# A change to a kernel

A Trainium2 kernel in raw Bass. Each change is traced through the code before it is run; then its result is given, and at the end why.

## The inputs

From the reference program:

~~~python
D_MODEL = 1024
BATCH = 1
SEQ = 1024
DEPTH = 1
DEC_BATCH = 8
DEC_SEQ = 1
PAST_LEN = 8192
PAGE_SIZE = 128
MIX_WIDTH = D_MODEL
HEAD_DIM = 64
RWKV_WIDTH = MIX_WIDTH // 2
RWKV_HEADS = RWKV_WIDTH // HEAD_DIM
RWKV_DECAY_LORA = 64
RWKV_A_LORA = 64
RWKV_GATE_LORA = 128
RWKV_GN_EPS = 64e-5
SWA_WIDTH = MIX_WIDTH - RWKV_WIDTH
SWA_HEADS = SWA_WIDTH // HEAD_DIM
SWA_KV_HEADS = 2
SWA_GROUP = SWA_HEADS // SWA_KV_HEADS
WINDOW = 128
ROPE_THETA = 10000.0
ATTN_SCALE = HEAD_DIM ** -0.5
D_FF = 2816
CONV_WIDTH = 3
NORM_EPS = 1e-6
MASK_VALUE = -1e30
RWKV_SIZES = (RWKV_WIDTH, RWKV_WIDTH, RWKV_WIDTH, RWKV_DECAY_LORA, RWKV_A_LORA, RWKV_GATE_LORA)
RWKV_COLS = sum(RWKV_SIZES)
SWA_SIZES = (SWA_WIDTH, SWA_KV_HEADS * HEAD_DIM, SWA_KV_HEADS * HEAD_DIM)
PROJ_COLS = RWKV_COLS + sum(SWA_SIZES)
kernel_name = 'hymba_rwkv7_swa_sink_convffn_step'
~~~

The reference program's inputs, by name, type and shape:

~~~text
x_prompt: float32 [1, 1024, 1024]
x_sample: float32 [8, 1, 1024]
state_rwkv_wkv: float32 [1, 8, 8, 64, 64]
state_rwkv_shift: float32 [1, 8, 1792]
cache_swa_k: float32 [1, 8, 128, 2, 64]
cache_swa_v: float32 [1, 8, 128, 2, 64]
state_ffn_conv: float32 [1, 8, 2, 5632]
c_prompt: float32 [1, 1024]
c_sample: float32 [8, 1024]
w_ada: float32 [1, 1024, 6144]
b_ada: float32 [1, 6144]
norm_pre_mix: float32 [1, 1024]
norm_post_mix: float32 [1, 1024]
norm_pre_ffn: float32 [1, 1024]
norm_post_ffn: float32 [1, 1024]
w_in: float32 [1, 1024, 2560]
rwkv_mu: float32 [1, 1792]
rwkv_w0: float32 [1, 512]
rwkv_w_up: float32 [1, 64, 512]
rwkv_a0: float32 [1, 512]
rwkv_a_up: float32 [1, 64, 512]
rwkv_g_up: float32 [1, 128, 512]
rwkv_k_k: float32 [1, 512]
rwkv_k_a: float32 [1, 512]
rwkv_r_k: float32 [1, 8, 64]
rwkv_ln_w: float32 [1, 512]
rwkv_ln_b: float32 [1, 512]
swa_sinks: float32 [1, 8]
w_out: float32 [1, 1024, 1024]
ffn_w_up: float32 [1, 1024, 5632]
ffn_conv_w: float32 [1, 3, 5632]
ffn_conv_b: float32 [1, 5632]
ffn_w_down: float32 [1, 2816, 1024]
~~~

## The kernel

This version passes the check below. Parts that the changes do not touch are left out, as marked.

~~~python
from contextlib import ExitStack
import numpy as np
import concourse.bass as bass
from concourse import mybir
F32 = mybir.dt.float32
F32R = mybir.dt.float32r
U32 = mybir.dt.uint32
ALU = mybir.AluOpType
ACT = mybir.ActivationFunctionType
AX = mybir.AxisListType
P = 128
D = 1024
KD = D // P
T = 1024
NS = 8
N = T + NS
SL = N // 3
HD = 64
RW = 512
NJ = RW // P
RC = 14
PC = 20
FF = 2816
FC = FF // P
CW = 3
C = 64
NCH = T // C
NT = T // P
PW = N + 2
PO = 2
# ... lines 31 to 51 left out
def build_program(nc, io):
    ctx = ExitStack()
    with ctx:
# ... lines 55 to 78 left out
        (PT,), REM = place([("PT", [P, PC, PW], F32)], PT0)
        (xT,), _ = place([("xT", [P, KD, N], F32)], PT0 + 12 * PW * 4)
        (XS,), RING = place([("XS", [P, KD, 2, N], F32R)], REM)
        (raw, spl), TMP = place([("raw", [P, 4, D], F32), ("spl", [P, 2, 2, D], F32R)], RING)
# ... lines 83 to 91 left out
        (dif,), _ = place([("dif", [P, 2, N], F32)], TMP)
# ... lines 93 to 98 left out
        (Alpha, R, Aff, Beta, Tm, aTm, W1, bTm, NbT, Yc, kTm, TT, NkT, vTm, _, _, Ein, St) = (
            UNI[:, n] for n in range(NU))
# ... lines 101 to 111 left out
        sWKV = KB[:].rearrange("p u c -> p (u c)").rearrange("p (v k) -> p v k", k=HD)
        (MO, X2, sqs, sq2, rsC), at2 = place([
            ("MO", [P, KD, N], F32), ("X2", [P, KD, N], F32), ("sqs", [P, N], F32), ("sq2", [P, 2, N], F32),
            ("rsC", [P, N], F32)], PT0)
        assert at2 <= REM
        (acc, U, Z, G, act2, ftail, conv_st, sqF), at2 = place([
            ("acc", [P, KD, N], F32), ("U", [P, 2, N], F32), ("Z", [P, 2, N], F32), ("G", [P, N], F32),
            ("act2", [P, 2, 2, N], F32R), ("ftail", [P, 2 * FC, NS + 2], F32), ("conv_st", [P, 2, 2 * FC, NS], F32),
            ("sqF", [P, N], F32)], PT0)
        assert at2 <= REM
        (raw3, spl3), at2 = place([("raw3", [P, 3, D], F32), ("spl3", [P, 3, 2, D], F32R)], RING)
        (X1,), _ = place([("X1", [P, KD, N], F32)], REM)
# ... lines 124 to 131 left out
        ps = ctx.enter_context(nc.psum_tensor("ps", [P, 8, 512], F32))
# ... lines 133 to 139 left out
        def slices(ap):
            return ap.rearrange("p (s t) -> p s t", s=3)
        def three(bank_set):
            return ps[:, 3 * bank_set:3 * bank_set + 3, 0:SL]
# ... lines 144 to 151 left out
        ones, ident, bones = const("ones"), const("ident"), const("headsum")
        dve_step, act_step = sem("dve_step"), sem("act_step")
# ... lines 154 to 158 left out
        h_ready, h_hi, h_lo = sem("h_ready"), sem("h_hi"), sem("h_lo")
        w_hi, w_lo = sem("w_hi"), sem("w_lo")
        proj_ready, proj_out = sem("proj_ready"), sem("proj_out")
        S = {}
        LAST_LEVEL = len(LEVELS) - 1
        GROUPS = [("M", "aT"), ("MT", "NbT", "bT"), ("MkT", "NkT", "kT")]
# ... lines 165 to 167 left out
        FIRST_BANK = {0: (0, 2), 1: (4, 0), 2: (4, 0), len(GROUPS) - 4: (0, 2), len(GROUPS) - 3: (0, 2),
# ... lines 169 to 173 left out
        ON_ACT = {"aT", "bT", "kT", "W1", "H", "E", "O"} | {f"Y{n}" for n in range(len(LEVELS))}
        dve_steps = [x for x in STEPS if x not in ON_ACT]
        act_steps = [x for x in STEPS if x in ON_ACT]
        def evacuated(name, pair, half):
            order = act_steps if name in ON_ACT else dve_steps
            return s("unit_act" if name in ON_ACT else "unit_dve"), (pair * len(order) + order.index(name)) * 2 + half + 1
        def computed(name, pair, half):
            return s("unit_mm"), (pair * len(GROUPS) + GROUP_OF[name]) * 2 + half + 1
# ... lines 182 to 186 left out
        def banks_of(group, half):
            first = FIRST_BANK[group][half]
# ... lines 189 to 201 left out
        def overlapped(chain, prep):
            order = []
# ... lines 204 to 212 left out
        def s(name):
            if name not in S:
                S[name] = sem(name)
            return S[name]
# ... lines 217 to 220 left out
        def _(sp):
            def dma(dst, src, signal):
                return nc.sync.dma_start(dst, src).then_inc(signal, 16)
# ... lines 224 to 230 left out
            def load(tile, slot, used, count):
                sp.wait_ge(used, count)
# ... lines 233 to 243 left out
            sp.wait_ge(s("shift_saved"), 1)
# ... lines 245 to 247 left out
            sp.wait_ge(s("kvrow_ready"), 1)
            dma(io["o_ks"][:, P - 1, :], kvrow[:, 0, :], s("cache_out"))
            dma(io["o_vs"][:, P - 1, :], kvrow[:, 1, :], s("cache_out"))
            dma(io["o_kvp"], PT[:, 18:20, PW - NS - P:PW - NS], s("kvp_out"))
            sp.wait_ge(s("cache_out"), 64)
            dma(Kf[:], io["o_ks"].rearrange("b s d -> s b d"), s("cache_in"))
            dma(Vf[:], io["o_vs"].rearrange("b s d -> s b d"), s("cache_in"))
            with sp.Fori(0, (ADA_B - 4) // 4) as i:
                for j in range(4):
                    load(one(io["ada"], i * 4 + (ADA_A + 4 + j)), j, ada_used, i * 4 + (ADA_A + 1 + j))
# ... lines 258 to 269 stand in the diff
                dma(scr_o.rearrange("b h u v -> (b h) u v")[:, vh], Osm[64 * vh:64 * vh + 64], s("scro_out"))
            sp.wait_ge(s("scro_out"), 32)
            dma(OR[:], scr_o.rearrange("b h u v -> b (h u v)"), s("or_in"))
            sp.wait_ge(s("state_ready"), NJ * NCH)
            dma(io["o_wkvp"], WO[:], s("states_out"))
            sp.wait_ge(s("o_sample"), 1)
            sp.wait_ge(s("states_out"), 32)
            for n in range(4):
                dma(raw[:, n], io["w_out"][n], raw_in[n])
# ... lines 279 to 285 stand in the diff
                dma(x1_dram[:, k], X2[:, k], s("x1_out"))
            sp.wait_ge(w_lo, PC + KD)
            sp.wait_ge(s("out_ready"), KD)
            def tile(src, slot, count):
                if count is not None:
                    sp.wait_ge(s("w3_lo"), count)
                dma(raw3[:, slot], src, s(f"raw3_in{slot}"))
            for m, c in enumerate((0, FC, 1, FC + 1)):
                tile(io["up"][c], m % 3, None if m < 3 else m - 2)
            sp.wait_ge(s("h2_lo"), KD)
# ... lines 296 to 302 left out
            sp.wait_ge(s("x1_out"), 16 * KD)
            sp.wait_ge(s("ffn_mm"), JOBS - KD)
            dma(X1[:], x1_dram, s("x1_in"))
            sp.wait_ge(s("conv_done"), 2 * FC)
            dma(io["o_tail"], ftail[:], small_out)
            dma(io["o_prev"], conv_st[:, 1], small_out)
            for k in range(KD):
                sp.wait_ge(s("y_ready"), k + 1)
                dma(io["o_y"][:, k], acc[:, k], s("y_out"))
# ... lines 312 to 318 stand in the diff
                for k in range(KD):
                    pe.wait_ge(ready, k + 1)
                    for t in range(3):
                        mm = nc.tensor.matmul(ps[:, 3 + t, 0:SL], ones, square_of(k)[:, t * SL:(t + 1) * SL],
                                              start=(k == 0), stop=(k == KD - 1))
                    mm.then_inc(used, 1)
            def ada_tile(n, bank, loads):
                pe.wait_ge(raw_in[n % 4], loads * 16)
                for x in range(2):
                    k = n % 4 * 2 + x
                    mm = nc.tensor.matmul(ps[0:9, bank, :], cTs[:, k, :], raw[:, n % 4, x * 512:(x + 1) * 512],
                                          start=(k == 0), stop=(k == KD - 1))
                mm.then_inc(ada_used, 1)
            def ada_turn(g, bank, at):
                pe.wait_ge(s("ada_row"), g + 1)
                for i in range(4):
# ... lines 335 to 349 stand in the diff
                for x in range(4):
                    ada_tile(4 * g + x, 6 + g % 2, g + 1)
                if g == 0:
# ... lines 353 to 355 left out
                    ada_turn(g - 1, 0, (g - 1) * 36)
            ada_turn(ADA_A // 4 - 1, 0, ADA_A * 9 - 36)
            for n in range(4):
# ... lines 359 to 365 stand in the diff
                    pe.wait_ge(proj_out, i * 2 + (3 + j))
                    product(j, spl[:, j], XS[:]).then_inc(proj_ready, 1)
            pe.wait_ge(proj_out, PC)
# ... lines 369 to 410 left out
            def values(u):
                i, kv = u // 2, u % 2
                pe.wait_ge(s("probs_turned"), u + 1)
                if u >= 1:
                    pe.wait_ge(s("mixed"), u)
# ... lines 416 to 466 left out
            def by_head_sum(bank, src):
                for t in range(3):
                    mm = nc.tensor.matmul(ps[:, bank + t, 0:SL], bones, src[:, t * SL:(t + 1) * SL],
                                          start=True, stop=True)
                return mm
# ... lines 472 to 516 left out
            def chunks(j):
# ... lines 518 to 534 left out
                def both(name, half, stationary, moving):
                    group = GROUP_OF[name]
                    free_banks(group, half)
                    bank = banks_of(group, half)[0]
# ... lines 539 to 544 left out
                def wide(name, half, stationary, moving):
                    group = GROUP_OF[name]
                    free_banks(group, half)
                    n, first = len(GROUPS[group]), banks_of(group, half)[0]
# ... lines 549 to 567 left out
                for n in range(len(LEVELS)):
# ... lines 569 to 582 left out
                    for half in range(2):
                        pe.wait_ge(*evacuated(f"Y{n}", j, half))
# ... lines 585 to 587 left out
                for half in range(2):
                    pe.wait_ge(*evacuated(f"ZT{LAST_LEVEL}", j, half))
                    pe.wait_ge(s("t_first"), t_copies(j, LAST_LEVEL + 1, half))
                    pe.wait_ge(*evacuated("W1", j, half))
                    wide("G", half, TB, A_W1)
                for half in range(2):
                    pe.wait_ge(*evacuated("G", j, half))
                    wide("A", half, BB, B_NBT)
                for half in range(2):
                    pe.wait_ge(*evacuated("H", j, half))
# ... lines 598 to 620 left out
            for j in range(NJ + 1):
# ... lines 622 to 626 left out
                if j == NJ - 1:
                    pe.wait_ge(s("smp_ready"), NJ)
# ... lines 629 to 632 left out
                if j < NJ:
                    chain = chunks(j)
            pe.wait_ge(s("or_in"), 16)
            for j in range(NJ):
                mm = nc.tensor.transpose(ps[:, 5, j * NS:(j + 1) * NS], OR[:, j * P:(j + 1) * P], ident[0:NS, 0:NS])
            mm.then_inc(s("or_turns"), 1)
# ... lines 639 to 668 stand in the diff
                for name, count in waits:
                    pe.wait_ge(s(name), count)
                product(off % 2, spl3[:, (1 + x) % 3], XS[:]).then_inc(s("ffn_mm"), 1)
            def down(i, w3):
                pe.wait_ge(s("w3_lo"), w3)
                pe.wait_ge(s("g_lo"), i * 2)
                for k in range(KD):
# ... lines 676 to 680 left out
                    else:
                        pe.wait_ge(s("down_out"), i * 8 + (y - 10))
                    first = down_slot(i)
# ... lines 684 to 690 left out
                    mm.then_inc(s("ffn_mm"), 1)
            LAST = FC // 2
            def is_last(i):
                return isinstance(i, int) and i == LAST
            def up2(i):
                return i * 4 if is_last(i) else i * 4 + 1
            def down_slot(i):
# ... lines 698 to 709 stand in the diff
                up(i, 3, 9, i * 6 + 2, [("down_out", i * 8 - 1)])
# ... lines 711 to 721 stand in the diff
            def link(ins):
                mark[0] += 1
                ins.then_inc(act_step, 1)
                act.wait_ge(act_step, mark[0])
            def inverse_root(dst, src, bias, scale):
                link(nc.scalar.activation(dst, src, ACT.Ln, bias=bias, scale=scale))
                return nc.scalar.activation(dst, dst, ACT.Exp, scale=-0.5)
# ... lines 729 to 731 left out
            def ada_out(g, bank):
# ... lines 733 to 735 left out
                nc.scalar.activation(ada_row[:], ps[0:9, bank, :], ACT.Copy).then_inc(s("ada_row"), 1)
            for k in range(KD):
                if k >= 2:
                    act.wait_ge(sq_used, k - 1)
                nc.scalar.activation(sqA[k % 2], xT[:, k], ACT.Square).then_inc(sq_ready, 1)
            act.wait_ge(zeros_set, 1)
            act.wait_ge(sq_used, KD)
            inverse_root(slices(rs[:]), three(1), eps[:, 0:1], 1.0 / D).then_inc(std_ready, 1)
            for g in range(ADA_A // 4):
                ada_out(g, 6 + g % 2)
            def whi(slot2, slot4):
                nc.scalar.activation(spl[:, slot2, 0], raw[:, slot4], ACT.Copy).then_inc(w_hi, 1)
# ... lines 748 to 750 left out
            for k in range(KD):
                act.wait_ge(h_ready, k + 1)
                nc.scalar.activation(XS[:, k, 0], hA[k % 2], ACT.Copy).then_inc(h_hi, 1)
            def evac(n, bank_set):
                nc.scalar.activation(PT[:, bass.ds(n, 1), PO:PW].rearrange("p o (s t) -> p (o s) t", s=3),
                                     three(bank_set), ACT.Copy).then_inc(proj_out, 1)
            for n in range(2):
                act.wait_ge(proj_ready, n + 1)
# ... lines 759 to 761 left out
            with act.Fori(0, (PC - 4) // 4) as i:
                for j in range(4):
                    act.wait_ge(proj_ready, i * 4 + (3 + j))
# ... lines 765 to 767 left out
            for n in range(PC - 2, PC):
                act.wait_ge(proj_ready, n + 1)
                evac(n, n % 2)
            nc.scalar.dma_start(rope[:], io["rope"]).then_inc(s("rope_in"), 16)
            for n in range(2):
                act.wait_ge(s("v_turns"), n + 1)
                nc.scalar.activation(VA[:, 4 * n:4 * n + 4, :], ps[:, 6, :].rearrange("p (i c) -> p i c", c=P),
                                     ACT.Copy).then_inc(s("v_turned"), 1)
# ... lines 776 to 822 left out
            def prepare(piece, j):
# ... lines 824 to 854 left out
                elif piece == "ends":
# ... lines 856 to 862 left out
                    if j >= 1:
                        act.wait_ge(*computed("O", j - 1, 1))
                    nc.scalar.activation(vTm, ps[:, 4:6, :].rearrange("p b (i c) -> p (b i) c", c=C),
                                         ACT.Copy).then_inc(s("v_tokens"), 1)
            def evacuate(name, j, half):
                u = slice(8 * half, 8 * half + 8)
                src = results(name, half)
                act.wait_ge(*computed(name, j, half))
# ... lines 871 to 873 left out
                if name[0] == "Y":
                    nc.scalar.activation(Yc[:, u], src, ACT.Copy).then_inc(s("y_compact"), 1)
                    nc.scalar.activation(AB[0:HD, u, 0:HD], src[0:HD], ACT.Copy).then_inc(s("unit_act"), 1)
                    return
                if name == "O":
                    dst = PT[:, 8 + j, PO:PO + T].rearrange("p (u c) -> p u c", c=C)
                else:
                    dst = {"aT": aTm, "bT": bTm, "kT": kTm, "W1": W1, "H": hm(j), "E": Ein}[name]
                nc.scalar.activation(dst[:, u], src, ACT.Copy).then_inc(s("unit_act"), 1)
            def first_head(j, level, half):
                u = slice(8 * half, 8 * half + 8)
                act.wait_ge(*evacuated("MT" if level == 0 else f"ZT{level - 1}", j, half))
                nc.scalar.activation(TB[0:HD, u, 0:HD], TT[0:HD, u], ACT.Copy).then_inc(s("t_first"), 1)
            for j in range(NJ + 1):
# ... lines 888 to 892 left out
                if j == NJ - 1:
                    act.wait_ge(s("smp_turns"), 1)
                    act.wait_ge(s("bonus"), NJ)
                    nc.scalar.activation(SM48[:], ps[0:48, 6, :], ACT.Copy).then_inc(s("sm48_ready"), 1)
                if j < NJ:
# ... lines 898 to 900 left out
                                evacuate(name, j, half)
                            else:
                                first_head(j, 0 if name == "MT" else int(name[2:]) + 1, half)
# ... lines 904 to 920 stand in the diff
            whi_out(0)
            whi_out(1)
            for n in range(KD):
                act.wait_ge(s("out_ready"), n + 1)
                if n + 2 < KD:
                    whi_out(n + 2)
                if n >= 2:
                    act.wait_ge(s("sq_added"), n - 1)
                nc.scalar.activation(slices(sq2[:, n % 2]), three(n % 2), ACT.Square).then_inc(s("sq_c"), 1)
                nc.scalar.activation(slices(MO[:, n]), three(n % 2), ACT.Copy).then_inc(s("out_out"), 1)
            act.wait_ge(s("sq_total"), 1)
            inverse_root(slices(rsC[:]), three(0), eps[:, 0:1], 1.0 / D).then_inc(s("std2"), 1)
# ... lines 933 to 941 stand in the diff
                if used is not None:
                    act.wait_ge(s("ffn_mm"), used)
                nc.scalar.activation(spl3[:, m_slot, 0], raw3[:, m_slot], ACT.Copy).then_inc(s("w3_hi"), 1)
            for m in range(3):
                w3(m, 1, None)
            for k in range(KD):
                act.wait_ge(s("h2_ready"), k + 1)
                nc.scalar.activation(XS[:, k, 0], MO[:, k], ACT.Copy).then_inc(s("h2_hi"), 1)
            def evac_up(c, chunk, job, bank_set, before):
                act.wait_ge(s("ffn_mm"), job)
# ... lines 952 to 955 left out
                nc.scalar.activation(slices(Z[:, c]), three(bank_set), ACT.Identity, bias=col(b, chunk),
                                     scale=col(a, chunk)).then_inc(s("up_out"), 1)
            def gate_up(pair, slot):
                act.wait_ge(s("conv_done"), pair * 2 + 1)
                nc.scalar.activation(Z[:, 0], Z[:, 0], ACT.Silu).then_inc(s("silu_done"), 1)
                act.wait_ge(s("g_done"), pair + 2)
                nc.scalar.activation(act2[:, slot, 0], G[:], ACT.Copy).then_inc(s("g_hi"), 1)
            act.wait_ge(s("ffn_mm"), 1)
# ... lines 964 to 973 left out
            def act_body(i, last):
# ... lines 975 to 983 left out
                if not last:
                    w3(0, i * 2 + 3, i * 12 + 4)
                evac_up(1, i * 2 + (FC + 1), i * 12 + 4, 1, i * 2 + 2)
                gate_up(i * 2 + 1, 1)
            with act.Fori(1, FC // 2 - 1) as i:
                act_body(i, False)
            act_body(FC // 2 - 1, True)
# ... lines 991 to 999 stand in the diff
            pool.wait_ge(consts_in, 16 * 6)
            pool.wait_ge(mod_ready, 1)
            pool.wait_ge(s("shift_saved"), 1)
            pool.wait_ge(s("rotated"), 5)
            for n, c in enumerate((12, 13, 0, 4, 8, 1, 5, 9, 2, 6, 10, 3, 7, 11)):
                d = difP[:, n % 3]
                x = PT[:, c, PO:PW]
# ... lines 1007 to 1013 left out
                nc.gpsimd.tensor_tensor(x, x, d, ALU.add).then_inc(s("shifted"), 1)
# ... lines 1015 to 1017 left out
            eye = const("eye").unsqueeze(1).broadcast_to([P, NCH, C])
            for j in range(NJ):
                if j >= 1:
                    pool.wait_ge(*computed("G", j - 1, 1))
# ... lines 1022 to 1027 stand in the diff
            def link(ins):
                mark[0] += 1
                ins.then_inc(dve_step, 1)
                dve.wait_ge(dve_step, mark[0] + past[0])
            link(nc.vector.memset(eps[:, 0:1], NORM_EPS))
            link(nc.vector.memset(eps[:, 2:3], 0.0))
            nc.vector.memset(eps[:, 1:2], GN_EPS).then_inc(zeros_set, 1)
            dve.wait_ge(consts_in, 16 * 6)
            dve.wait_ge(std_ready, 1)
            def modulation(first, count, bank):
                dve.wait_ge(s("ada_turned"), (first + count) // 4)
# ... lines 1039 to 1057 left out
            def low(k):
                dve.wait_ge(h_hi, k + 1)
                nc.vector.tensor_tensor(XS[:, k, 1], hA[k % 2], XS[:, k, 0].bitcast(F32),
                                        ALU.subtract).then_inc(h_lo, 1)
            for k in range(KD):
                if k >= 2:
                    dve.wait_ge(h_lo, k - 1)
                link(nc.vector.tensor_tensor(hA[k % 2][:, T:N], xT[:, k, T:N], gs1[:, k, 1:9], ALU.mult))
                link(nc.vector.tensor_tensor(hA[k % 2][:, T:N], hA[k % 2][:, T:N], mod[:, k, 1:9], ALU.add))
                nc.vector.tensor_scalar(hA[k % 2][:, 0:T], xT[:, k, 0:T], gs1[:, k, 0:1], mod[:, k, 0:1],
                                        ALU.mult, ALU.add).then_inc(h_ready, 1)
# ... lines 1069 to 1078 left out
            nc.vector.memset(PT[:, :, 0:PO], 0.0).then_inc(mod_ready, 1)
# ... lines 1080 to 1200 left out
            def evacuate(name, j, half):
# ... lines 1202 to 1227 left out
                else:
                    dst = (Aff if name == "A" else R)[:, u]
                    ins = nc.vector.tensor_tensor(dst, dst, out, ALU.add)
                ins.then_inc(s("unit_dve"), 1)
            def chain(j, c):
# ... lines 1233 to 1237 left out
                dst = St[:, c + 1] if c + 1 < NCH else WO[:, j]
                nc.vector.tensor_tensor(dst, ps[:, 7, 0:C], Ein[:, c], ALU.add).then_inc(s("state_ready"), 1)
# ... lines 1240 to 1243 left out
            def sample(n):
                if n == 0:
                    dve.wait_ge(s("wkv_in"), 16 * 5)
                    link(nc.vector.tensor_tensor(sTmp, sWKV, over_v(0), ALU.mult))
                elif n == 1:
                    link(nc.vector.tensor_reduce(sa[:], sTmp, AX.X, ALU.add))
                elif n == 2:
                    link(nc.vector.tensor_tensor(sWKV, sWKV, over_v(1), ALU.mult))
                elif n == 3:
                    link(nc.vector.tensor_tensor(sTmp, over_k(sa), over_v(3), ALU.mult))
                elif n == 4:
                    link(nc.vector.tensor_tensor(sWKV, sWKV, sTmp, ALU.subtract))
                elif n == 5:
                    link(nc.vector.tensor_tensor(sTmp, over_k(V32), over_v(2), ALU.mult))
                elif n == 6:
                    link(nc.vector.tensor_tensor(sWKV, sWKV, sTmp, ALU.add))
                elif n == 7:
                    link(nc.vector.tensor_tensor(sTmp, sWKV, over_v(4), ALU.mult))
                elif n == 8:
                    nc.vector.tensor_reduce(Osm[:], sTmp, AX.X, ALU.add).then_inc(s("sample_o"), 1)
            for j in range(NJ + 1):
                for piece, c in overlapped(j >= 1, j < NJ):
                    if piece != "chain":
# ... lines 1267 to 1274 stand in the diff
                            if name[0] == "Y":
                                u = slice(8 * half, 8 * half + 8)
                                dve.wait_ge(s("y_compact"), y_copies(j, int(name[1:]), half))
# ... lines 1278 to 1298 stand in the diff
            wl = [0]
# ... lines 1300 to 1335 stand in the diff
                                        ALU.subtract).then_inc(s("w3_lo"), 1)
            def low_h(k):
                dve.wait_ge(s("h2_hi"), k + 1)
# ... lines 1339 to 1348 stand in the diff
                    low_h(k - 1)
            low_h(KD - 1)
            dve.wait_ge(s("x1_out"), 16 * KD)
            dve.wait_ge(s("h2_lo"), KD)
            link(nc.vector.memset(acc[:], 0.0))
# ... lines 1354 to 1360 left out
            nc.vector.tensor_tensor(conv_add[:], conv_add[:], cu, ALU.add).then_inc(s("g_done"), 1)
            dve.wait_ge(s("g_done"), 1)
            def conv(c, chunk, count):
                dve.wait_ge(s("up_out"), count)
# ... lines 1365 to 1373 left out
            def form(pair, slot):
                dve.wait_ge(s("silu_done"), pair + 1)
                dve.wait_ge(s("conv_done"), pair * 2 + 2)
                nc.vector.tensor_tensor(G[:], Z[:, 0], Z[:, 1], ALU.mult).then_inc(s("g_done"), 1)
# ... lines 1378 to 1391 left out
            def add_down(i, last):
                for k in range(KD):
                    y = k + 1
                    dve.wait_ge(s("ffn_mm"), i * 12 - (8 if last else 7) + y)
                    bs = (y - 1) % 2 if last else y % 2
                    nc.vector.tensor_tensor(slices(acc[:, k]), slices(acc[:, k]), three(bs), ALU.add
                                            ).then_inc(s("down_out"), 1)
# ... lines 1399 to 1413 left out
            rounds, links = FC // 2 - 2, 12
# ... lines 1415 to 1417 left out
                dve_body(i, False)
                assert mark[0] - before == links
            mark[0] += (rounds - 1) * links
# ... lines 1421 to 1436 stand in the diff
    i = np.arange(P)
    c = {}
    c["ident"] = np.eye(P)
    c["swap"] = (i[:, None] == (i[None, :] ^ 32))
    c["headsum"] = (i[:, None] // HD == i[None, :] // HD)
    c["ones"] = np.ones((P, P))
# ... lines 1443 to 1528 left out
def kernel(**inputs):
# ... lines 1530 to 1533 left out
    io = {n: nc.dram_tensor(n, a.shape, mybir.dt.from_np(a.dtype), kind="ExternalInput").ap()
          for n, a in arrays.items()}
    for n, shape in OUTPUTS:
        io[n] = nc.dram_tensor(n, shape, F32, kind="ExternalOutput").ap()
# ... lines 1538 to 1540 left out
~~~

## The check

Each version is built for the chip and then run in the instruction-level simulator with its race detector on. The run must end, and the outputs must be finite and agree with the reference within bounds. A version can fail by a data race, a semaphore race, a deadlock, NaN or inf, wrong values, a read of memory that it has not written, or a refusal by the build. The simulator fills memory that was never written with NaN and refuses most reads of bytes that still belong to an earlier tile.

## Change 1, to the kernel above

~~~diff
--- before.py
+++ after.py
@@ -258,12 +258,12 @@
             sp.wait_ge(s("sm48_ready"), 1)
             dma(scr_a.rearrange("q b c -> (q b) c"), SM48[:], s("scr_out"))
             sp.wait_ge(s("scr_out"), 16)
-            sp.wait_ge(*computed("W1", NJ - 1, 1))
-            dma(sWKV, io["wkv"].rearrange("p (v k) -> p v k", k=HD), s("wkv_in"))
-            sp.wait_ge(*computed("H", NJ - 1, 1))
+            sp.wait_ge(s("beta_bd"), NJ)
             for vh in range(2):
                 dma(V6[64 * vh:64 * vh + 64], scr_a.rearrange("q b (h k) -> (b h) q k", k=HD), s("wkv_in"))
                 dma(V32[64 * vh:64 * vh + 64], scr_a[5].rearrange("b (h u v) -> (b h) u v", u=2, v=32)[:, vh], s("wkv_in"))
+            sp.wait_ge(*computed("W1", NJ - 1, 1))
+            dma(sWKV, io["wkv"].rearrange("p (v k) -> p v k", k=HD), s("wkv_in"))
             sp.wait_ge(s("sample_o"), 1)
             dma(io["o_wkvs"], sWKV, s("states_out"))
             for vh in range(2):
@@ -279,7 +279,8 @@
             for n in range(4, KD):
                 sp.wait_ge(w_lo, PC + n - 3)
                 dma(raw[:, n % 4], io["w_out"][n], raw_in[n % 4])
-            sp.wait_ge(s("mix_ready"), 8)
+            sp.wait_ge(s("mix_lo_a"), NJ)
+            sp.wait_ge(s("mix_lo_r"), NJ)
             dma(X2[:], io["xT"], s("x2_in"))
             for k in range(KD):
                 sp.wait_ge(s("x1_ready"), k + 1)
@@ -312,7 +313,8 @@
             sp.wait_ge(s("y_out"), 16 * KD)
             sp.wait_ge(small_out, 16 * 3)
             sp.wait_ge(s("kvp_out"), 16)
-        XB = (12, 18)
+        XG = [PT[:, 12, PO:PW], PT[:, 18, PO:PW], dif[:, 0], dif[:, 1]]
+        POOL_FROM = 5
         @block.tensor
         def _(pe):
             def sum_squares(square_of, ready, used):
@@ -335,15 +337,15 @@
                     mm = nc.tensor.transpose(ps[:, bank, at + i * 9:at + i * 9 + 9], ada_row[:, i * P:(i + 1) * P],
                                              ident[0:9, 0:9])
                 mm.then_inc(s("ada_turned"), 1)
-            def product(bank_set, w, x, x_ready=None):
-                for k in range(KD):
+            def product(bank_set, w, x, x_ready=None, order=range(KD)):
+                for k in order:
                     if x_ready is not None:
-                        pe.wait_ge(x_ready, k + 1)
+                        pe.wait_ge(*x_ready(k))
                     for n, (a, b) in enumerate(((0, 0), (0, 1), (1, 0))):
                         for t in range(3):
                             mm = nc.tensor.matmul(ps[:, 3 * bank_set + t, 0:SL], w[:, a, k * P:(k + 1) * P],
                                                   x[:, k, b, t * SL:(t + 1) * SL],
-                                                  start=(k == 0 and n == 0), stop=(k == KD - 1 and n == 2))
+                                                  start=(k == order[0] and n == 0), stop=(k == order[-1] and n == 2))
                 return mm
             pe.wait_ge(silu_c, 1)
             for g in range(ADA_A // 4):
@@ -359,7 +361,7 @@
                 pe.wait_ge(w_lo, n + 1)
                 if n >= 2:
                     pe.wait_ge(proj_out, n - 1)
-                product(n % 2, spl[:, n % 2], XS[:], h_lo if n == 0 else None).then_inc(proj_ready, 1)
+                product(n % 2, spl[:, n % 2], XS[:], (lambda k: (h_lo, k + 1)) if n == 0 else None).then_inc(proj_ready, 1)
             with pe.Fori(0, (PC - 4) // 2) as i:
                 for j in range(2):
                     pe.wait_ge(w_lo, i * 2 + (5 + j))
@@ -639,30 +641,65 @@
             pe.wait_ge(s("o_sample"), 1)
             pe.wait_ge(*evacuated("O", NJ - 1, 1))
             pe.wait_ge(s("sig_g"), 1)
-            for j in range(NJ):
-                if j >= 1:
-                    pe.wait_ge(s("gated"), j)
-                by_head_sum(0, PT[:, 8 + j, PO:PW]).then_inc(s("gn_mean"), 1)
-                pe.wait_ge(s("gn_square"), j + 1)
-                by_head_sum(3, PT[:, XB[j % 2], PO:PW]).then_inc(s("gn_var"), 1)
+            def gn_gate(j, bank):
                 for t in range(3):
-                    mm = nc.tensor.matmul(ps[:, t, 0:SL], g_up[:, j * P:(j + 1) * P],
+                    mm = nc.tensor.matmul(ps[:, bank + t, 0:SL], g_up[:, j * P:(j + 1) * P],
                                           PT[:, 13, PO + t * SL:PO + (t + 1) * SL], start=True, stop=True)
                 mm.then_inc(s("gn_gate"), 1)
-            pe.wait_ge(s("mix_ready"), 8)
-            pe.wait_ge(s("gated"), NJ)
+            def gn_mean(j, bank):
+                by_head_sum(bank, PT[:, 8 + j, PO:PW]).then_inc(s("gn_mean"), 1)
+            def gn_var(j, bank):
+                pe.wait_ge(s("gn_square"), j + 1)
+                by_head_sum(bank, XG[j]).then_inc(s("gn_var"), 1)
+            gn_mean(0, 0)
+            gn_mean(1, 3)
+            pe.wait_ge(s("centred"), 1)
+            gn_var(0, 0)
+            pe.wait_ge(s("centred"), 2)
+            gn_mean(2, 3)
+            pe.wait_ge(s("gn_std"), 1)
+            gn_var(1, 0)
+            pe.wait_ge(s("centred"), 3)
+            gn_mean(3, 3)
+            pe.wait_ge(s("gn_std"), 2)
+            gn_var(2, 0)
+            pe.wait_ge(s("centred"), 4)
+            gn_gate(0, 3)
+            pe.wait_ge(s("gn_std"), 3)
+            gn_var(3, 0)
+            pe.wait_ge(s("gated"), 1)
+            gn_gate(1, 3)
+            pe.wait_ge(s("gn_std"), 4)
+            gn_gate(2, 0)
+            pe.wait_ge(s("gated"), 2)
+            gn_gate(3, 3)
+            def mixed(k):
+                return (s("mix_lo_a"), k - 3) if k >= 4 else (s("mix_lo_r"), k + 1)
+            mix_order = list(range(4, KD)) + list(range(4))
             for n in range(KD):
                 pe.wait_ge(w_lo, PC + n + 1)
-                if n >= 2:
+                if n < 2:
+                    pe.wait_ge(s("gated"), n + 3)
+                else:
                     pe.wait_ge(s("out_out"), n - 1)
-                product(n % 2, spl[:, n % 2], XS[:]).then_inc(s("out_ready"), 1)
-            for n in range(2):
-                pe.wait_ge(s("sq_sum"), n + 1)
-                pe.wait_ge(s("out_out"), KD)
+                product(n % 2, spl[:, n % 2], XS[:], mixed if n == 0 else None, mix_order).then_inc(s("out_ready"), 1)
+            def total_of_squares(bank_set, most, added, last, count):
+                pe.wait_ge(s("sq_added"), added)
+                for src, start in ((most, True), (last, False)):
+                    if not start:
+                        pe.wait_ge(s("sq_c"), count)
+                    for t in range(3):
+                        mm = nc.tensor.matmul(ps[:, 3 * bank_set + t, 0:SL], ones, src[:, t * SL:(t + 1) * SL],
+                                              start=start, stop=not start)
+                mm.then_inc(s("sq_total"), 1)
+            pe.wait_ge(s("out_out"), KD)
+            total_of_squares(0, sqs, KD - 1, sq2[:, (KD - 1) % 2], KD)
+            for k in range(KD):
+                pe.wait_ge(s("sq_c"), KD + k + 1)
                 for t in range(3):
-                    mm = nc.tensor.matmul(ps[:, 3 * n + t, 0:SL], ones, sqs[:, t * SL:(t + 1) * SL],
-                                          start=True, stop=True)
-                mm.then_inc(s("sq_total"), 1)
+                    mm = nc.tensor.matmul(ps[:, 3 + t, 0:SL], ones, sq2[:, k % 2, t * SL:(t + 1) * SL],
+                                          start=(k == 0), stop=(k == KD - 1))
+                mm.then_inc(s("sq_summed"), 1)
             pe.wait_ge(s("std2"), 2)
             def up(i, x, off, w3, waits):
                 pe.wait_ge(s("w3_lo"), w3)
@@ -698,12 +735,12 @@
                 return 1 if is_last(i) else 2
             def down_set(i, y):
                 return (y - 1) % 2 if is_last(i) else y % 2
-            pe.wait_ge(s("h2_lo"), KD)
             for m in range(4):
                 pe.wait_ge(s("w3_lo"), m + 1)
                 if m >= 2:
                     pe.wait_ge(s("up_out"), m - 1)
-                product(m % 2, spl3[:, m % 3], XS[:]).then_inc(s("ffn_mm"), 1)
+                product(m % 2, spl3[:, m % 3], XS[:], (lambda k: (s("h2_lo"), k + 1)) if m == 0 else None
+                        ).then_inc(s("ffn_mm"), 1)
             with pe.Fori(1, LAST) as i:
                 up(i, 0, 0, i * 6 - 1, [("up_out", i * 4 - 1)])
                 down(i, i * 6 + 1)
@@ -711,11 +748,8 @@
                 up(i, 4, 10, i * 6 + 3, [("down_out", i * 8)])
                 up(i, 5, 11, i * 6 + 4, [("up_out", i * 4 + 2)])
             down(LAST, 3 * FC)
-            pe.wait_ge(s("sq_sum"), 3)
             pe.wait_ge(s("down_out"), KD * LAST)
-            for t in range(3):
-                mm = nc.tensor.matmul(ps[:, t, 0:SL], ones, sqF[:, t * SL:(t + 1) * SL], start=True, stop=True)
-            mm.then_inc(s("sq_total"), 1)
+            total_of_squares(0, sqF, 2 * (KD - 1), Z[:, (KD - 1) % 2], 3 * KD)
         @block.scalar
         def _(act):
             mark = [0]
@@ -904,17 +938,27 @@
             act.wait_ge(s("or_turns"), 1)
             nc.scalar.activation(PT[:, 8:12, PO + T:PW], ps[:, 5, 0:4 * NS].rearrange("p (j b) -> p j b", b=NS),
                                  ACT.Copy).then_inc(s("o_sample"), 1)
+            def gn_square(j):
+                act.wait_ge(s("centred"), j + 1)
+                nc.scalar.activation(XG[j], PT[:, j, PO:PW], ACT.Square).then_inc(s("gn_square"), 1)
+            def gn_std(j):
+                act.wait_ge(s("gn_var"), j + 1)
+                inverse_root(slices(XG[j]), ps[:, 0:3, 0:SL], eps[:, 1:2], 1.0 / HD).then_inc(s("gn_std"), 1)
+            def mix_hi(k, row, signal):
+                nc.scalar.activation(XS[:, k, 0], PT[:, row, PO:PW], ACT.Copy).then_inc(s(signal), 1)
+            gn_square(0)
+            gn_square(1)
+            gn_std(0)
+            act.wait_ge(s("states_out"), 32)
+            mix_hi(4, 14, "mix_hi_a")
+            for j in (1, 2, 3):
+                if j < 3:
+                    gn_square(j + 1)
+                gn_std(j)
+                mix_hi(4 + j, 14 + j, "mix_hi_a")
             for j in range(NJ):
-                X = PT[:, XB[j % 2], PO:PW]
-                act.wait_ge(s("centred"), j + 1)
-                nc.scalar.activation(X, PT[:, j, PO:PW], ACT.Square).then_inc(s("gn_square"), 1)
-                act.wait_ge(s("gn_var"), j + 1)
-                inverse_root(slices(X), three(1), eps[:, 1:2], 1.0 / HD).then_inc(s("gn_std"), 1)
                 act.wait_ge(s("gated"), j + 1)
-                if j == 0:
-                    act.wait_ge(s("states_out"), 32)
-                nc.scalar.activation(XS[:, j, 0], PT[:, j, PO:PW], ACT.Copy).then_inc(s("mix_hi"), 1)
-                nc.scalar.activation(XS[:, 4 + j, 0], PT[:, 14 + j, PO:PW], ACT.Copy).then_inc(s("mix_hi"), 1)
+                mix_hi(j, j, "mix_hi_r")
             def whi_out(n):
                 act.wait_ge(raw_in[n % 4], ((ADA_A + ADA_B + PC + n) // 4 + 1) * 16)
                 whi(n % 2, n % 4)
@@ -933,9 +977,9 @@
             for k in range(KD):
                 act.wait_ge(s("x1_ready"), k + 1)
                 if k >= 2:
-                    act.wait_ge(s("sq_added"), KD + k - 1)
+                    act.wait_ge(s("sq_summed"), k - 1)
                 nc.scalar.activation(sq2[:, k % 2], X2[:, k], ACT.Square).then_inc(s("sq_c"), 1)
-            act.wait_ge(s("sq_total"), 2)
+            act.wait_ge(s("sq_summed"), KD)
             inverse_root(slices(rsC[:]), three(1), eps[:, 0:1], 1.0 / D).then_inc(s("std2"), 1)
             def w3(m_slot, in_count, used):
                 act.wait_ge(s(f"raw3_in{m_slot}"), in_count * 16)
@@ -991,9 +1035,9 @@
             for k in range(KD):
                 act.wait_ge(s("down_out"), KD * (FC // 2 - 1) + k + 1)
                 if k >= 2:
-                    act.wait_ge(s("sq_added"), 2 * KD + k - 1)
+                    act.wait_ge(s("sq_added"), KD - 1 + k - 1)
                 nc.scalar.activation(Z[:, k % 2], acc[:, k], ACT.Square).then_inc(s("sq_c"), 1)
-            act.wait_ge(s("sq_total"), 3)
+            act.wait_ge(s("sq_total"), 2)
             inverse_root(slices(G[:]), three(0), eps[:, 0:1], 1.0 / D).then_inc(s("std2"), 1)
         @block.gpsimd
         def _(pool):
@@ -1022,6 +1066,32 @@
                     pool.wait_ge(s("t_first"), t_copies(j - 1, LAST_LEVEL + 1, 1))
                 nc.gpsimd.tensor_copy(Tm, eye)
                 nc.gpsimd.tensor_copy(TT, eye).then_inc(s("eyes"), 1)
+            for j in range(NJ):
+                pool.wait_ge(s("mix_hi_a"), j + 1)
+                nc.gpsimd.tensor_tensor(XS[:, 4 + j, 1], PT[:, 14 + j, PO:PW], XS[:, 4 + j, 0].bitcast(F32), ALU.subtract
+                                        ).then_inc(s("mix_lo_a"), 1)
+            def add_squares(src, total, count, added):
+                for k in range(KD - 1):
+                    pool.wait_ge(s("sq_c"), count + k + 1)
+                    if k == 0:
+                        nc.gpsimd.tensor_copy(total, src(k)).then_inc(s("sq_added"), 1)
+                    else:
+                        pool.wait_ge(s("sq_added"), added + k)
+                        nc.gpsimd.tensor_tensor(total, total, src(k), ALU.add).then_inc(s("sq_added"), 1)
+            def scale(dst, src, by):
+                for k in range(POOL_FROM, KD):
+                    nc.gpsimd.tensor_tensor(dst[:, k, 0:T], src[:, k, 0:T], by[:, 0:T], ALU.mult).then_inc(s("scaled"), 1)
+            add_squares(lambda k: sq2[:, k % 2], sqs[:], 0, 0)
+            pool.wait_ge(s("std2"), 1)
+            pool.wait_ge(s("out_out"), KD)
+            scale(MO, MO, rsC)
+            pool.wait_ge(s("std2"), 2)
+            pool.wait_ge(s("x1_ready"), KD)
+            scale(MO, X2, rsC)
+            add_squares(lambda k: Z[:, k % 2], sqF[:], 2 * KD, KD - 1)
+            pool.wait_ge(s("std2"), 3)
+            pool.wait_ge(s("down_out"), KD * (FC // 2))
+            scale(acc, acc, G)
         @block.vector
         def _(dve):
             mark, past = [0], [0]
@@ -1267,8 +1337,8 @@
                         prepare(piece, j)
                     else:
                         chain(j - 1, c)
-                        if j == NJ and c >= 5:
-                            sample(c - 5)
+                        if j == NJ and c < 9:
+                            sample(c)
                 if j < NJ:
                     for name in STEPS:
                         for half in range(2):
@@ -1278,21 +1348,39 @@
                                 nc.vector.tensor_copy(AB[HD:P, u, HD:P], Yc[HD:P, u]).then_inc(s("y_second"), 1)
                             elif name in dve_steps:
                                 evacuate(name, j, half)
-            for j in range(NJ):
-                Y, X = PT[:, j, PO:PW], PT[:, XB[j % 2], PO:PW]
+            def centre(j):
                 dve.wait_ge(s("gn_mean"), j + 1)
-                nc.vector.scalar_tensor_tensor(slices(Y), three(0), -1.0 / HD, slices(PT[:, 8 + j, PO:PW]), ALU.mult,
-                                               ALU.add).then_inc(s("centred"), 1)
+                nc.vector.scalar_tensor_tensor(slices(PT[:, j, PO:PW]), three(j % 2), -1.0 / HD,
+                                               slices(PT[:, 8 + j, PO:PW]), ALU.mult, ALU.add).then_inc(s("centred"), 1)
+            def normalised(j):
+                Y = PT[:, j, PO:PW]
                 dve.wait_ge(s("gn_std"), j + 1)
-                link(nc.vector.tensor_tensor(Y, Y, X, ALU.mult))
+                link(nc.vector.tensor_tensor(Y, Y, XG[j], ALU.mult))
                 link(nc.vector.tensor_scalar(Y, Y, param("rwkv_ln_w", j), param("rwkv_ln_b", j), ALU.mult, ALU.add))
                 link(nc.vector.tensor_tensor(Y, Y, PT[:, 4 + j, PO:PW], ALU.add))
+            def gated(j, bank_set):
+                Y = PT[:, j, PO:PW]
                 dve.wait_ge(s("gn_gate"), j + 1)
-                nc.vector.tensor_tensor(slices(Y), three(0), slices(Y), ALU.mult).then_inc(s("gated"), 1)
-                dve.wait_ge(s("mix_hi"), 2 * j + 2)
-                nc.vector.tensor_tensor(XS[:, j, 1], Y, XS[:, j, 0].bitcast(F32), ALU.subtract).then_inc(s("mix_ready"), 1)
-                nc.vector.tensor_tensor(XS[:, 4 + j, 1], PT[:, 14 + j, PO:PW], XS[:, 4 + j, 0].bitcast(F32),
-                                        ALU.subtract).then_inc(s("mix_ready"), 1)
+                nc.vector.tensor_tensor(slices(Y), three(bank_set), slices(Y), ALU.mult).then_inc(s("gated"), 1)
+            def mix_low(j):
+                dve.wait_ge(s("mix_hi_r"), j + 1)
+                nc.vector.tensor_tensor(XS[:, j, 1], PT[:, j, PO:PW], XS[:, j, 0].bitcast(F32), ALU.subtract
+                                        ).then_inc(s("mix_lo_r"), 1)
+            centre(0)
+            centre(1)
+            centre(2)
+            normalised(0)
+            centre(3)
+            gated(0, 1)
+            normalised(1)
+            gated(1, 1)
+            normalised(2)
+            gated(2, 0)
+            mix_low(0)
+            normalised(3)
+            gated(3, 1)
+            for j in range(1, NJ):
+                mix_low(j)
             link(nc.vector.tensor_tensor(gate[:, 0], mod[:, 16:24], params("norm_post_mix").unsqueeze(2).broadcast_to([P, KD, 9]), ALU.mult))
             link(nc.vector.tensor_tensor(gate[:, 1], mod[:, 40:48], params("norm_post_ffn").unsqueeze(2).broadcast_to([P, KD, 9]), ALU.mult))
             norm_scale(gs2, "norm_pre_ffn", 32)
@@ -1300,36 +1388,28 @@
             def low_out(n):
                 dve.wait_ge(w_hi, PC + n + 1)
                 w_low(n % 2, n % 4).then_inc(w_lo, 1)
-            def add_square(k, src, total, first):
-                dve.wait_ge(s("sq_c"), first + k + 1)
-                if k == 0:
-                    nc.vector.tensor_copy(total, src).then_inc(s("sq_added"), 1)
-                else:
-                    dve.wait_ge(s("sq_added"), first + k)
-                    nc.vector.tensor_tensor(total, total, src, ALU.add).then_inc(s("sq_added"), 1)
             low_out(0)
             low_out(1)
-            for n in range(KD):
-                if n + 2 < KD:
-                    low_out(n + 2)
-                add_square(n, sq2[:, n % 2], sqs[:], 0)
-            dve.wait_ge(s("sq_added"), KD)
-            nc.vector.memset(sc_mod[:, 0:1], 0.0).then_inc(s("sq_sum"), 1)
+            for n in range(2, KD):
+                low_out(n)
+            def over_rows(x):
+                return x[:, T:N].unsqueeze(1).broadcast_to([P, KD, NS])
             dve.wait_ge(s("std2"), 1)
             dve.wait_ge(s("x2_in"), 16)
             dve.wait_ge(s("out_out"), KD)
+            mo, x2 = MO[:, :, T:N], X2[:, :, T:N]
+            link(nc.vector.tensor_tensor(mo, mo, over_rows(rsC), ALU.mult))
+            link(nc.vector.tensor_tensor(mo, mo, gate[:, 0, :, 1:9], ALU.mult))
+            link(nc.vector.tensor_tensor(x2, x2, mo, ALU.add))
             for k in range(KD):
-                link(nc.vector.tensor_tensor(MO[:, k], MO[:, k], rsC[:], ALU.mult))
-                link(nc.vector.tensor_tensor(MO[:, k, T:N], MO[:, k, T:N], gate[:, 0, k, 1:9], ALU.mult))
-                link(nc.vector.tensor_tensor(X2[:, k, T:N], X2[:, k, T:N], MO[:, k, T:N], ALU.add))
+                if k < POOL_FROM:
+                    link(nc.vector.tensor_tensor(MO[:, k, 0:T], MO[:, k, 0:T], rsC[:, 0:T], ALU.mult))
+                else:
+                    dve.wait_ge(s("scaled"), k - POOL_FROM + 1)
                 nc.vector.scalar_tensor_tensor(X2[:, k, 0:T], MO[:, k, 0:T], gate[:, 0, k, 0:1], X2[:, k, 0:T], ALU.mult,
                                                ALU.add).then_inc(s("x1_ready"), 1)
-                if k >= 1:
-                    add_square(k - 1, sq2[:, (k - 1) % 2], sqs[:], KD)
-            add_square(KD - 1, sq2[:, 1], sqs[:], KD)
-            dve.wait_ge(s("sq_added"), 2 * KD)
-            nc.vector.memset(sc_mod[:, 1:2], 0.0).then_inc(s("sq_sum"), 1)
             dve.wait_ge(s("std2"), 2)
+            dve.wait_ge(s("x1_ready"), KD)
             def low3(slot, count):
                 dve.wait_ge(s("w3_hi"), count)
                 nc.vector.tensor_tensor(spl3[:, slot, 1], raw3[:, slot], spl3[:, slot, 0].bitcast(F32),
@@ -1339,10 +1419,14 @@
                 nc.vector.tensor_tensor(XS[:, k, 1], MO[:, k], XS[:, k, 0].bitcast(F32), ALU.subtract).then_inc(s("h2_lo"), 1)
             for m in range(3):
                 low3(m, m + 1)
+            link(nc.vector.tensor_tensor(mo, x2, over_rows(rsC), ALU.mult))
+            link(nc.vector.tensor_tensor(mo, mo, gs2[:, :, 1:9], ALU.mult))
+            link(nc.vector.tensor_tensor(mo, mo, mod[:, 24:32, 1:9], ALU.add))
             for k in range(KD):
-                link(nc.vector.tensor_tensor(MO[:, k], X2[:, k], rsC[:], ALU.mult))
-                link(nc.vector.tensor_tensor(MO[:, k, T:N], MO[:, k, T:N], gs2[:, k, 1:9], ALU.mult))
-                link(nc.vector.tensor_tensor(MO[:, k, T:N], MO[:, k, T:N], mod[:, 24 + k, 1:9], ALU.add))
+                if k < POOL_FROM:
+                    link(nc.vector.tensor_tensor(MO[:, k, 0:T], X2[:, k, 0:T], rsC[:, 0:T], ALU.mult))
+                else:
+                    dve.wait_ge(s("scaled"), (KD - POOL_FROM) + k - POOL_FROM + 1)
                 nc.vector.tensor_scalar(MO[:, k, 0:T], MO[:, k, 0:T], gs2[:, k, 0:1], mod[:, 24 + k, 0:1], ALU.mult,
                                         ALU.add).then_inc(s("h2_ready"), 1)
                 if k >= 1:
@@ -1421,16 +1505,18 @@
             past[0] = 0
             dve_body(FC // 2 - 1, True)
             add_down(FC // 2, True)
-            for k in range(KD):
-                add_square(k, Z[:, k % 2], sqF[:], 2 * KD)
-            dve.wait_ge(s("sq_added"), 3 * KD)
-            nc.vector.memset(sc_mod[:, 2:3], 0.0).then_inc(s("sq_sum"), 1)
             dve.wait_ge(s("std2"), 3)
             dve.wait_ge(s("x1_in"), 16)
+            dve.wait_ge(s("down_out"), KD * (FC // 2))
+            out, x1 = acc[:, :, T:N], X1[:, :, T:N]
+            link(nc.vector.tensor_tensor(out, out, over_rows(G), ALU.mult))
+            link(nc.vector.tensor_tensor(out, out, gate[:, 1, :, 1:9], ALU.mult))
+            link(nc.vector.tensor_tensor(out, out, x1, ALU.add))
             for k in range(KD):
-                link(nc.vector.tensor_tensor(acc[:, k], acc[:, k], G[:], ALU.mult))
-                link(nc.vector.tensor_tensor(acc[:, k, T:N], acc[:, k, T:N], gate[:, 1, k, 1:9], ALU.mult))
-                link(nc.vector.tensor_tensor(acc[:, k, T:N], acc[:, k, T:N], X1[:, k, T:N], ALU.add))
+                if k < POOL_FROM:
+                    link(nc.vector.tensor_tensor(acc[:, k, 0:T], acc[:, k, 0:T], G[:, 0:T], ALU.mult))
+                else:
+                    dve.wait_ge(s("scaled"), 2 * (KD - POOL_FROM) + k - POOL_FROM + 1)
                 nc.vector.scalar_tensor_tensor(acc[:, k, 0:T], acc[:, k, 0:T], gate[:, 1, k, 0:1], X1[:, k, 0:T], ALU.mult,
                                                ALU.add).then_inc(s("y_ready"), 1)
 def _consts():
~~~

### Trace

1. Hunks in order.
 - SP: `V6`/`V32` loads now wait `beta_bd` and come before the `sWKV` load.
 - SP: the `X2` load waits `mix_lo_a` and `mix_lo_r`, both NJ.
 - `XB` becomes `XG` (PT rows 12 and 18, `dif[:, 0]`, `dif[:, 1]`); `POOL_FROM = 5`.
 - PE: `product` gains an order and a callable wait.
 - PE: the group-norm loop is unrolled over banks 0-2 and 3-5; square totals use `sq_total`, `sq_summed` and `sq_added`.
 - ACT: `gn_square`, `gn_std` and `mix_hi` are split, with new counts for squares.
 - Pool: takes the low parts of XS 4..7, the square sums, and scaling of k = 5..7.
 - DVE: `sample(c)` for c < 9; `centre`, `normalised`, `gated`, `mix_low`; batched T:N rows.

2. SP loads. `sample(0)` waits `wkv_in` 16 * 5. The DMAs are two V6, two V32 and one sWKV, so 80 is the full count. All five are issued before SP waits `sample_o`, so no cycle appears there. The bytes that V6 and V32 share with the working units are in left-out placements, and so is the increment of `beta_bd`. Whether NJ of it frees those bytes cannot be seen.

3. `X2` load. PT rows are 1034 * 4 = 4136 bytes. MO and X2 take 33024 bytes each, so X2 ends at byte 66048, inside row 15. Rows 14 and 15 are read by ACT, then by Pool before `mix_lo_a`. Rows 8..11 are read by `centre`, row 12 by `normalised`, and row 13 by `gn_gate`, whose fourth signal precedes `gated(3)`. The reads of rows 8..13, and `normalised(3)`'s read of row 7, whose last 64 bytes X2 also takes, come before `mix_lo_r` reaches 4; with the wait for `mix_lo_a` the load is ordered.

4. `product` with an order. n = 0 passes `mixed`: k = 4 waits `mix_lo_a` 1, k = 7 waits 4, k = 0 waits `mix_lo_r` 1, k = 3 waits 4. The start flag falls at `order[0]` = 4 and stop at `order[-1]` = 3. The group is whole. The default range supports the same indexing. In the FFN, m = 0 waits `h2_lo` k + 1, and DVE gives eight of those.

5. Do XG's new bytes collide? `gn_square(0)` and `(1)` write rows 12 and 18. `gn_square(2)` writes `dif[:, 0]` after ACT has passed `states_out` 32. What else shares TMP is partly left out. `spl3` runs 4096 bytes past RING's 32768, into `dif[:, 0]`, but ACT writes that after both norms. No fault is visible. Row 18 against the `kvp_out` DMA: the earlier code's write of the row also shows no wait on that signal, and a left-out line may hold it.

6. Group norm banks, by hand on PE:
 - `gn_mean(0, 0)` writes banks 0-2; `gn_mean(1, 3)` writes banks 3-5.
 - after `centred` 1, `gn_var(0, 0)` writes banks 0-2.
 - after `centred` 2, `gn_mean(2, 3)` writes banks 3-5.
 - after `gn_std` 1 and `gn_square` 2, `gn_var(1, 0)` writes banks 0-2.
 - after `centred` 3, `gn_mean(3, 3)` writes banks 3-5.

 DVE: `centre(j)` waits `gn_mean` j + 1 and reads `three(j % 2)`, where `three(0)` is `ps[:, 0:3, 0:SL]` and `three(1)` is banks 3-5. j = 0 reads banks 0-2, a match. j = 1 reads banks 3-5, a match. j = 3 reads banks 3-5, a match. j = 2 reads banks 0-2, while its mean is in banks 3-5. So `centre(2)` reads the set that holds the variance sum of j = 0, or that of j = 1.

7. Is that stray read ordered with the other users of banks 0-2? The preceding `gn_var(0, 0)` is, because TensorE's matmuls complete in order and `gn_mean` 3 comes after it. The next write, `gn_var(1, 0)`, is reached after `pe.wait_ge(s("gn_std"), 1)` and `gn_square` 2. ACT gives these from `centred` 2 and `gn_var` 1. None needs `centred` 3, and PE waits for `centred` 3 only afterwards, before `gn_mean(3, 3)`. Nothing puts the DVE read of banks 0-2 before or after the PE write there.

8. The same read also meets ACT. `gn_std(0)` reads `ps[:, 0:3, 0:SL]` once `gn_var` reaches 1. `centre(2)` reads those banks once `gn_mean` reaches 3. Neither waits on the other. The Trainium skill's PSUM page counts two engines' reads of one bank and quadrant as a collision too. This makes a second unordered pair on banks 0-2. The values would be wrong as well, since a variance sum is taken as the mean of j = 2.

9. Gate banks. `gn_gate(0, 3)` follows `centred` 4 and is read by `gated(0, 1)`. `gn_gate(1, 3)` waits `gated` 1, and `gated(1, 1)` reads it. `gn_gate(2, 0)` waits `gn_std` 4, so ACT's last variance read is done; `gated(2, 0)` matches. `gn_gate(3, 3)` waits `gated` 2 and matches `gated(3, 1)`. The first output product waits `gated` 3 for set 0, the second `gated` 4 for set 1. These agree.

10. Is there a cycle in the unrolled order? DVE does centre 0, 1, 2, then waits `gn_std` 1. ACT gives it from squares 0 and 1 and variance 0. `centre(3)` needs `gn_mean` 4. PE reaches that through `gn_square` 2, `gn_std` 1 and `centred` 3, all given by then. `gated(0)` needs `gn_gate` 1, which needs `centred` 4. `gn_std(2)` needs `gn_var` 3, after `gn_std` 2. `gn_var(3)` needs square 4, which ACT issues at j = 2 before `gn_std(2)`. No wait closes on itself.

11. Square sums. Pool adds k = 0..6, so `sq_added` reaches 7 and PE adds the last tile with `start=False`. ACT's n = 7 waits `sq_added` 6, so tile 5 has been added before `sq2[:, 1]` is reused. The second norm uses `sq_summed` k - 1 for reuse and KD at the end. The third starts at 7: ACT's k = 2 waits 8, and PE waits 14 and `sq_c` 24. `sq_total` goes 1 then 2, matching ACT.

12. Scaling. `scaled` totals 3, 6 and 9; DVE waits 1..3, then 4..6, then 7..9. Pool's columns 0:T are disjoint from DVE's batched T:N. `rsC` is rewritten after ACT passes `x1_ready` 8, which follows all reads of the first root. Pool's second pass waits `x1_ready` KD before overwriting MO. The last pass waits `std2` 3 and `down_out` 88. Pool's operands are all SBUF.

13. Weighing. The certain fault is the bank set that `three(j % 2)` picks at j = 2. It gives wrong numbers, but before any output is compared, the read of banks 0-2 stands unordered against the PE write of `gn_var(1, 0)` and the ACT read of `gn_std(0)`. The race detector should meet that first. An alias in the early V6/V32 loads is possible, unseen, and would carry the same letter. The forecast is a data race on PSUM, with wrong values next in rank.

Verdict before the run: it fails with a data race (chance of passing: 4 in 100).

### Result

The version failed with a data race.

~~~text
PsumBankConflict: PSUM bank conflict (core 0): DVE READ(ps) and the earlier Activation READ(ps) both use PSUM bank 0, partitions 0-31, and nothing orders them: the earlier instruction is Activation instruction #472 and engine DVE is only synchronized with Activation instructions through #470.
Prior Instruction I-7332 : ACT Activation wait:S[gn_var]>=1 out=[dt.float32@PT_66_set+12410:[[20680, 128], [1, 1032]]] in=[dt.float32@ps_set:[[4096, 128], [512, 3], [1, 344]], dt.float32@eps_64_set+1:[[4, 128], [1, 1]], 0.015625, 0] func=ActivationFunctionType.Ln  update:S[act_step]++1
Current Instruction I-9109 : DVE TensorScalarPtr wait:S[gn_mean]>=3 out=[dt.float32@PT_66_set+2070:[[20680, 128], [1, 1032]]] in=[dt.float32@ps_set:[[4096, 128], [512, 3], [1, 344]], -0.015625, dt.float32@PT_66_set+10342:[[20680, 128], [1, 1032]]] op0=AluOpType.mult reverse0=False op1=AluOpType.add reverse1=False apply_transpose=False is_tensor_scalar_addr=False is_scalar_tensor_tensor=True is_tensor_tensor_scan=False negate_second_output=False  update:S[centred]++1
~~~

## Trying a fix

Steps 6 and 8 found it: I-7332 is the Ln of `gn_std(0)` on row 12 (offset 12410), and I-9109 is `centre(2)` (output offset 2070, `gn_mean` >= 3). Set 1 must be read for every j after 0; the gates' sets already match.

~~~diff
--- before.py
+++ after.py
@@ -1351,5 +1351,5 @@
             def centre(j):
                 dve.wait_ge(s("gn_mean"), j + 1)
-                nc.vector.scalar_tensor_tensor(slices(PT[:, j, PO:PW]), three(j % 2), -1.0 / HD,
+                nc.vector.scalar_tensor_tensor(slices(PT[:, j, PO:PW]), three(min(j, 1)), -1.0 / HD,
                                                slices(PT[:, 8 + j, PO:PW]), ALU.mult, ALU.add).then_inc(s("centred"), 1)
             def normalised(j):
~~~

`centre` now reads sets 0, 1, 1, 1, matching the banks of `gn_mean`. Each later mean waits for the preceding `centred`, and `gn_gate(0, 3)` waits for all four, so banks 3-5 are ordered; banks 0-2 keep only variance users there. No count changes. The remaining risk is a hidden fault in the early V6/V32 loads or the earlier `sample` steps, whose placements are left out. A pass is more likely than not. Chance of passing: 77 in 100.

The patched version passed the check.

The run confirms that nothing unordered is left for `centre(2)`; no chip run was made. The patch cures the fault and gives up nothing. Two remarks in the forecast are false. "Each later mean waits for the preceding `centred`": `gn_mean(1, 3)` has no such wait and needs none, since `centre(0)` reads only banks 0-2. "banks 0-2 keep only variance users": `gn_mean(0, 0)` and `gn_gate(2, 0)` write there too.

## Why change 1 failed

The Trainium skill's PSUM page decides the case: two engines may not use one bank and quadrant at the same time, and two reads count. The old loop was protected because its mean stayed in set 0, its variance in set 1, and its next mean waited for `gated`.

A chip would be harmed too: overlapping reads raise `PSUM_COLLISION` by that page. Even without overlap, a variance sum would be taken as a mean.

The trace in hindsight. The forecast was right: step 6 decided it by matching each mean's bank with `three(j % 2)`, and step 8 named the read pair that the message prints. Step 13 expected the detector to meet an unordered access at banks 0-2, and it reported the ACT pair. Step 1 is too broad on Pool: the squares of the second norm are summed on PE. A side remark in step 5 is false: "ACT writes that after both norms". The 4096 bytes past 32768 are `spl3[:, 2, 1]` (12288 + 5 * 4096 = 32768), which DVE's `low3` writes; ACT writes only part 0. Steps 2 and 5 rested partly on left-out placements and waits. The patched version keeps those loads, `XG` and the counts of steps 9 to 12, and passed, so the check finds no fault there.

To carry over. When the PSUM banks that a producing engine writes change, as when its loop is unrolled, list the bank of every produced sum beside the index expression of the consumer for each trip. Then see that any two engines' uses of one bank and quadrant, reads included, are ordered. A parity rule such as `j % 2` may fit only some trips.
